# A change to a kernel

A Trainium2 kernel in Tile. Each change is traced through the code before it is run; then its result is given, and at the end why.

## The inputs

From the reference program:

~~~python
D_MODEL = 1024
BATCH = 1
SEQ = 128
DEPTH = 1
DEC_BATCH = 1
DEC_SEQ = 2048
PAST_LEN = 128
GRID_W = 64
EPS = 1e-6
A_WIDTH = D_MODEL // 2
A_HEADS = 4
A_DV = A_WIDTH // A_HEADS
A_KWIDTH = A_WIDTH // 2
A_DK = A_KWIDTH // A_HEADS
A_RANK = 16
A_TAU = 16.0
A_CHUNK = 64
B_WIDTH = D_MODEL // 4
B_KSIZE = 31
C_WIDTH = D_MODEL // 4
C_HEADS = 4
C_HEAD_DIM = C_WIDTH // C_HEADS
C_CHUNK = 128
MIX_WIDTH = A_WIDTH + B_WIDTH + C_WIDTH
D_FF = 4 * D_MODEL
N_MOD = 6
IN_SPLITS = (
    A_KWIDTH,
    2 * A_KWIDTH,
    2 * A_KWIDTH + A_WIDTH,
    2 * A_KWIDTH + 2 * A_WIDTH,
    2 * A_KWIDTH + 2 * A_WIDTH + 2 * A_RANK,
    2 * A_KWIDTH + 2 * A_WIDTH + 2 * A_RANK + 2 * B_WIDTH,
)
IN_WIDTH = 2 * A_KWIDTH + 2 * A_WIDTH + 2 * A_RANK + 2 * B_WIDTH + 2 * C_WIDTH
kernel_name = "hybrid_gla_conformer_gmlp_diffusion_step"
_drawn_inputs = setup_inputs
def setup_inputs(seed: int = 0) -> dict:
    key = jax.random.key(seed)
    ks = jax.random.split(key, 32)
    f32 = jnp.float32
    L = DEPTH
    def nrm(k, shape, scale):
        return jax.random.normal(k, shape, f32) * scale
    return {
        "x_prompt": nrm(ks[0], (BATCH, SEQ, D_MODEL), 1.0),
        "x_sample": nrm(ks[1], (DEC_BATCH, DEC_SEQ, D_MODEL), 1.0),
        "c": nrm(ks[2], (DEC_BATCH, D_MODEL), 1.0),
        "state_gla": nrm(ks[3], (DEC_BATCH, DEPTH, 2, A_HEADS, A_DK, A_DV), 1.0),
        "c_ctx": nrm(ks[4], (D_MODEL,), 1.0),
        "w_mod": nrm(ks[5], (L, D_MODEL, N_MOD * D_MODEL), 0.5 * D_MODEL ** -0.5),
        "b_mod": nrm(ks[6], (L, N_MOD * D_MODEL), 0.05),
        "norm1_g": 1.0 + nrm(ks[7], (L, D_MODEL), 0.05),
        "w_in": nrm(ks[8], (L, D_MODEL, IN_WIDTH), D_MODEL ** -0.5),
        "w_a_gate": nrm(ks[9], (L, 2, A_RANK, A_KWIDTH), A_RANK ** -0.5),
        "b_a_gate": nrm(ks[10], (L, 2, A_KWIDTH), 0.5),
        "a_norm_g": 1.0 + nrm(ks[11], (L, A_DV), 0.05),
        "w_dw": nrm(ks[12], (L, B_KSIZE, 1, B_WIDTH), B_KSIZE ** -0.5),
        "b_ln_g": 1.0 + nrm(ks[13], (L, B_WIDTH), 0.05),
        "b_ln_b": nrm(ks[14], (L, B_WIDTH), 0.05),
        "c_ln_g": 1.0 + nrm(ks[15], (L, C_WIDTH), 0.05),
        "c_ln_b": nrm(ks[16], (L, C_WIDTH), 0.05),
        "w_s": nrm(ks[17], (L, C_HEADS, C_CHUNK, C_CHUNK), C_CHUNK ** -0.5),
        "b_s": 1.0 + nrm(ks[18], (L, C_HEADS, C_CHUNK), 0.1),
        "w_out": nrm(ks[19], (L, MIX_WIDTH, D_MODEL), MIX_WIDTH ** -0.5),
        "norm2_g": 1.0 + nrm(ks[20], (L, D_MODEL), 0.05),
        "w_ff1": nrm(ks[21], (L, D_MODEL, D_FF), D_MODEL ** -0.5),
        "w_ff2": nrm(ks[22], (L, D_FF, D_MODEL), D_FF ** -0.5),
        "final_g": 1.0 + nrm(ks[23], (D_MODEL,), 0.05),
    }
def setup_inputs(seed=0):
    import zlib
    import numpy as np
    out = dict(_drawn_inputs(seed))
    spreads = {}
    factors = {'state_gla': 8.0,
     'a_norm_g': 6.779,
     'b_ln_g': 8.0,
     'b_ln_b': 8.0,
     'c_ln_g': 8.0,
     'c_ln_b': 8.0,
     'b_s': 5.139,
     'norm2_g': 4.658}
    for name, (base, spread) in spreads.items():
        noise = np.random.default_rng([zlib.crc32(name.encode()), seed]).standard_normal(out[name].shape)
        drawn = base * np.exp(spread * noise) if base else spread * noise
        out[name] = __import__('jax').numpy.asarray(drawn.astype(out[name].dtype))
    for name, factor in factors.items():
        out[name] = (out[name] * factor).astype(out[name].dtype)
    return out
~~~

## The kernel

This version passes the check below. Parts that the changes do not touch are left out, as marked.

~~~python
import itertools
from contextlib import ExitStack
import concourse.bass as bass
import concourse.tile as tile
from concourse import mybir
from concourse.masks import make_identity
from concourse._compat import with_exitstack
F32 = mybir.dt.float32
F32R = mybir.dt.float32r
U32 = mybir.dt.uint32
AF = mybir.ActivationFunctionType
ALU = mybir.AluOpType
# ... lines 13 to 15 left out
P = 128
D = 1024
KD = D // P
NT = 17
NTOK = NT * P
H = 4
DK = 64
DV = 128
CH = 64
W_CONV = 31
# ... lines 26 to 28 left out
EPS = 1e-6
# ... lines 30 to 42 left out
):
    nc = tc.nc
    V, S, G, T = nc.vector, nc.scalar, nc.gpsimd, nc.tensor
    ld = nc.sync
    st = nc.gpsimd
# ... lines 48 to 51 left out
    def act(out, in_, func, scale=1.0, bias=0.0, **kw):
        S.activation(out=out, in_=in_, func=func, scale=scale, bias=bias, **kw)
    def stt(out, in0, scalar, in1, op0, op1):
        V.scalar_tensor_tensor(out=out, in0=in0, scalar=scalar, in1=in1, op0=op0, op1=op1)
    dram = ctx.enter_context(tc.tile_pool(name="dram", bufs=1, space=DRAM))
    hT_d = [dram.tile([P, 2, KD, P], F32R, name=f"hT_d{t}") for t in range(NT)]
    qd_d = [dram.tile([P, 512], F32, name=f"qd_d{t}") for t in range(NT)]
    oi_d = [dram.tile([P, 512], F32, name=f"oi_d{t}") for t in range(NT)]
    ss_d = [dram.tile([P, 512], F32, name=f"ss_d{n}") for n in range(2 * NT)]
    mix_d = [dram.tile([P, KD, P], F32, name=f"mix_d{t}") for t in range(NT)]
    x1_d = [dram.tile([P, D], F32, name=f"x1_d{t}") for t in range(NT)]
    mod_d = dram.tile([2, 4096], F32, name="mod_d")
    h2_d = [dram.tile([P, 2, KD, P], F32R, name=f"h2_d{t}") for t in range(NT)]
    const = ctx.enter_context(tc.tile_pool(name="const", bufs=1))
    ident = const.tile([P, P], F32, name="ident")
    make_identity(nc, ident)
    dec = const.tile([P, NT, H, 2], F32, name="dec")
# ... lines 69 to 72 left out
    def raw():
        return rawp.tile([P, D], F32, tag="raw", name="raw", bufs=3)
    def xp_tile():
        return rawp.tile([P, 1536], F32, tag="xp", name="xp", bufs=3)
    def cacc():
        return rawp.tile([P, D], F32, tag="cacc", name="cacc", bufs=1)
    def zbank():
# ... lines 80 to 85 stand in the diff
    def gelu2(out, ps, tmp):
        act(tmp, ps, AF.Square)
        stt(tmp, tmp, GELU_A, ps, ALU.add, ALU.mult)
        act(tmp, tmp, AF.Tanh, scale=GELU_S)
        stt(out, tmp, 1.0, ps, ALU.add, ALU.mult)
    def fm_cols(pool, vec, n, name):
        t_ = pool.tile([P, n], F32, name=name)
        ld.dma_start(out=t_, in_=vec.rearrange("(k p) -> p k", p=P), allow_slow_non_contiguous=True)
        return t_
    def split(hi, lo, src):
# ... lines 96 to 104 stand in the diff
        sb = p1.enter_context(tc.tile_pool(name="sb1", bufs=2))
        cs = cp.tile([16, P], F32, name="cs")
        ld.dma_start(out=cs[0:8], in_=c_ctx.rearrange("(k p) -> k p", p=P))
        ld.dma_start(out=cs[8:16], in_=c[0].rearrange("(k p) -> k p", p=P))
        sg0 = cp.tile([16, P], F32, name="sg0")
        first = S.activation(out=sg0, in_=cs, func=AF.Tanh, scale=0.5)
        with tc.issue_after(first.ins):
            S.preload_act_table_set("natural_log_exp_and_others")
# ... lines 113 to 119 stand in the diff
            xt = xp_tile()[:, 0:D]
            ld.dma_start(out=xt, in_=x_rows(t))
            xn = xp_tile()[:, 0:D]
            ssq = sb.tile([P, 1], F32, name="ssq", bufs=4)
            act(xn, xt, AF.Square, accum_out=ssq)
            rstd_of(ssq, ssq, D)
            V.tensor_scalar(xn, xt, ssq, None, op0=ALU.mult)
            return xn
        xn0 = prep_load(0)
        bm = cp.tile([2, 2 * D], F32, name="bm")
        ld.dma_start(out=bm, in_=b_mod[0:1, 0:2 * D].broadcast_to([2, 2 * D]))
        g1 = fm_cols(cp, norm1_g[0], KD, "g1")
        pm = [zbank() for _ in range(4)]
        for k in range(KD):
            for hf_ in range(2):
# ... lines 135 to 148 stand in the diff
        V.tensor_copy(out=sh1, in_=pcv[:, 0])
        for cd in range(2):
            stt(s1[:, cd, :], pcv[:, 1, cd, :], 1.0, g1, ALU.add, ALU.mult)
        wh, wl = [], []
        rlr = cp.tile([P, KD, 32], F32, name="rlr")
        ld.dma_start(out=rlr, in_=w_in[0, :, C_LR:C_LR + 32].rearrange("(k p) n -> p k n", p=P))
# ... lines 155 to 165 left out
        wg = cp.tile([P, H, 2, DK], F32R, name="wg")
        wgf = sb.tile([P, H, 2, DK], F32, name="la")
# ... lines 168 to 175 left out
        wgh = sb.tile([P, H, 2, DK], F32R, name="la")
        S.copy(out=wgh, in_=wgf)
        V.tensor_tensor(out=wg, in0=wgf, in1=wgh.bitcast(F32), op=ALU.subtract)
        S.copy(out=wg[0:64], in_=wgh[0:64].bitcast(F32))
        S.copy(out=wg[96:97], in_=wgh[96:97].bitcast(F32))
        tri = [cp.tile([P, P], F32, name=f"tri{z}") for z in range(2)]
        msk = [cp.tile([P, H, CH], F32, name=f"msk{z}") for z in range(2)]
# ... lines 183 to 192 left out
        NB = 2
        lrT = [cp.tile([P, P], F32R, name=f"lrT{i}") for i in range(NB)]
        atm = [[cp.tile([P, H, CH], F32, name=f"atm{z}{i}") for i in range(NB)] for z in range(2)]
        abd = [cp.tile([P, H, P], F32, name=f"abd{i}") for i in range(NB)]
# ... lines 197 to 201 left out
        oneh = cp.tile([P, 2, 2], F32, name="oneh")
# ... lines 203 to 206 left out
        def mod_half(b, half):
            c0 = 2 * D + b * 512
            if half == 0:
                macc[0] = cacc().rearrange("p (c n) -> p c n", c=2)
            acc = macc[0]
            for kq in range(2):
                k0 = half * 4 + kq * 2
                wm = raw().rearrange("p (k n) -> p k n", k=2)
                ld.dma_start(out=wm, in_=w_mod[0, k0 * P:(k0 + 2) * P, c0:c0 + 512]
                             .rearrange("(k p) n -> p k n", p=P))
                for kk in range(2):
                    k = k0 + kk
                    for cd in range(2):
                        if k == 0:
                            V.tensor_scalar(acc[:, cd, :], wm[:, kk, :], sc[:, cd, k:k + 1], None, op0=ALU.mult)
                        else:
                            stt(acc[:, cd, :], wm[:, kk, :], sc[:, cd, k:k + 1], acc[:, cd, :], ALU.mult, ALU.add)
# ... lines 224 to 230 stand in the diff
                st.dma_start(out=mod_d[:, b * 512:(b + 1) * 512], in_=br)
        def new_ss():
            return sb.tile([P, 512], F32, name="ss", bufs=4)
        s_cur = new_ss()
# ... lines 235 to 348 stand in the diff
                    hs = slice(h * P, (h + 1) * P)
                    stt(nxt[0:64, hs], s_cur[0:64, hs], dec[0:64, t, h, cc:cc + 1], pd[0:64, hs], ALU.mult, ALU.add)
                if n == 0:
                    ctx_b = sb.tile([P, 512], F32, name="ctxb", bufs=1)
                    S.copy(out=ctx_b[64:128, :], in_=pd[64:128, :])
# ... lines 354 to 356 left out
                if n == 1:
                    for h in range(H):
                        hs = slice(h * P, (h + 1) * P)
# ... lines 360 to 367 left out
                    s_cur = new_ss()
                    ld.dma_start(out=s_cur[0:64, :].rearrange("k (h v) -> k h v", h=H),
                                 in_=state_gla[0, 0, 0].rearrange("h k v -> k h v"))
                elif n == 2 * NT - 1:
                    ld.dma_start(out=s_cur[64:128, :].rearrange("k (h v) -> k h v", h=H),
                                 in_=state_gla[0, 0, 1].rearrange("h k v -> k h v"))
                    st.dma_start(out=ss_d[n], in_=s_cur)
# ... lines 375 to 389 stand in the diff
        cp = p2.enter_context(tc.tile_pool(name="cp2", bufs=1))
        sb = p2.enter_context(tc.tile_pool(name="sb2", bufs=2))
        wh, wl, gh, gl = [], [], [], []
        for k in range(KD):
            rw = raw()
# ... lines 395 to 408 left out
        ang = fm_cols(cp, a_norm_g[0], 1, "ang")
        blg = fm_cols(const, b_ln_g[0], 2, "blg")
        blb = fm_cols(const, b_ln_b[0], 2, "blb")
        clg = fm_cols(cp, c_ln_g[0], 2, "clg")
        for v_ in (ang, blg, blb, clg):
            V.tensor_scalar(v_, v_, 0.5, None, op0=ALU.mult)
        wdr = cp.tile([W_CONV, 256], F32, name="wdr")
        ld.dma_start(out=wdr, in_=w_dw[0, :, 0, :])
# ... lines 417 to 430 stand in the diff
        bsr = cp.tile([1, H, P], F32, name="bsr")
        ld.dma_start(out=bsr, in_=b_s[0:1])
        one1 = cp.tile([1, 64], F32, name="one1")
        V.memset(one1, 1.0)
        tcn = cp.tile([P, 2, P], F32, name="tcn")
# ... lines 436 to 443 stand in the diff
            V.bn_stats(bst, in_)
            mv = const.tile([P, 3], F32, name="mv", bufs=2)
            V.bn_aggr(mv[:, 0:2], bst)
            rstd_of(mv[:, 1:2], mv[:, 1:2], 1, eps)
            stt(mv[:, 2:3], mv[:, 0:1], -1.0, mv[:, 1:2], ALU.mult, ALU.mult)
            act(out, in_, AF.Identity, scale=mv[:, 1:2], bias=mv[:, 2:3])
        class Conv:
# ... lines 451 to 459 left out
            def put(self, t, src):
                r = self.tiles.index(t) * P // self.rw
                n = P // self.rw
                for ct in range(2):
                    S.copy(out=self.xp[:, ct, r:r + n, PAD:PAD + self.rw],
                           in_=src[:, ct * P:(ct + 1) * P].rearrange("p (r w) -> p r w", r=n))
            def steps(self):
                nt = len(self.tiles) * P
                self.acc = cacc().rearrange("p (c n) -> p c n", c=2)
                def tap(ct, w):
                    o_ = self.acc[:, ct, 0:nt].rearrange("p (r w) -> p r w", r=self.nr)
                    i_ = self.xp[:, ct, :, w:w + self.rw]
                    if w == 0:
                        V.tensor_scalar(o_, i_, wd[:, ct, 0:1], None, op0=ALU.mult)
# ... lines 474 to 490 stand in the diff
                        p_ = pc[:, ct * P:(ct + 1) * P]
                        act(th[:, ct, :], p_, AF.Tanh, scale=blg[:, ct:ct + 1], bias=blb[:, ct:ct + 1])
# ... lines 493 to 503 stand in the diff
                if f is None:
                    return
                f()
        cgroups = [[0], [13, 14, 15, 16], [9, 10, 11, 12], [5, 6, 7, 8], [3, 4], [1, 2]]
        order = [0] + list(range(NT - 1, 0, -1))
# ... lines 509 to 564 stand in the diff
                        for h in range(H):
                            hs = slice(h * P, (h + 1) * P)
# ... lines 567 to 596 stand in the diff
    CF = 2
    WB = 14
    wp = ctx.enter_context(tc.tile_pool(name="wp3", bufs=1))
    hp = ctx.enter_context(tc.tile_pool(name="hp", bufs=1))
# ... lines 601 to 606 left out
        return sb.tile([P, D], dt, tag="ex", name="ex", bufs=2)
    def h2_block():
        return [hp.tile([P, KD, BLK], F32R, tag=f"h2{a}", name=f"h2{a}", bufs=3) for a in range(2)]
    def g2row(dst, cd):
        ld.dma_start(out=dst, in_=mod_d[cd:cd + 1, 3 * D:4 * D].broadcast_to([P, D]))
    h2 = {}
    with ExitStack() as p3:
        sb = p3.enter_context(tc.tile_pool(name="sb3", bufs=2))
        wh, wl = [], []
# ... lines 616 to 623 left out
        g1r = ytile()
        ld.dma_start(out=g1r, in_=mod_d[1:2, 0:D].broadcast_to([P, D]))
        g2 = fm_cols(sb, norm2_g[0], KD, "g2")
        sh2 = sb.tile([P, 2, KD], F32, name="sh2", bufs=1)
        s2 = sb.tile([P, 2, KD], F32, name="s2", bufs=1)
        for cd in range(2):
            ld.dma_start(out=sh2[:, cd, :], in_=mod_d[cd, D:2 * D].rearrange("(k p) -> p k", p=P),
                         allow_slow_non_contiguous=True)
# ... lines 632 to 637 stand in the diff
                if t == 0:
                    g1r = ytile()
                    ld.dma_start(out=g1r, in_=mod_d[0:1, 0:D].broadcast_to([P, D]))
                if grp is GA and j < 8:
                    run(pending, 20 if j < 7 else 1000)
                mt = ytile()
                ld.dma_start(out=mt, in_=mix_d[t].rearrange("p k t -> p (k t)"))
                mh, ml = xtile(F32R), xtile(F32R)
                split(mh, ml, mt)
# ... lines 647 to 686 stand in the diff
        if rows["cd"] != cd:
            rows["g2"] = cacc()
            g2row(rows["g2"], cd)
            rows["cd"] = cd
        x1 = raw()
        ld.dma_start(out=x1, in_=x1_d[t])
        V.tensor_tensor(out=y, in0=y, in1=rows["g2"], op=ALU.mult)
        V.tensor_tensor(out=x1, in0=x1, in1=y, op=ALU.add)
        ssq = sb.tile([P, 1], F32, name="ssq4", bufs=4)
        act(y, x1, AF.Square, accum_out=ssq)
        rstd_of(ssq, ssq, D)
        stt(y, x1, ssq, fgr, ALU.mult, ALU.mult)
        st.dma_start(out=y_rows(t), in_=y)
    rows = {"cd": None, "g2": None}
    fgr = sb.tile([P, D], F32, name="fgr", bufs=1)
    ld.dma_start(out=fgr, in_=final_g.unsqueeze(0).broadcast_to([P, D]))
# ... lines 703 to 712 left out
            rl = sb.tile([P, BLK], F32, name="rl", bufs=2)
# ... lines 714 to 737 left out
    for gi, grp in enumerate((GA, GB)):
# ... lines 739 to 770 left out
def kernel(**inputs):
# ... lines 772 to 778 left out
    for name in _INS:
        a = _np.ascontiguousarray(inputs[name])
        arrays[f"in_{name}_dram"] = a
        args.append(nc.dram_tensor(f"in_{name}_dram", a.shape, _mybir.dt.from_np(a.dtype), kind="ExternalInput").ap())
    for i, (shape, dtype) in enumerate(_OUTS):
        dt = _mybir.dt.from_np(_np.dtype(dtype))
        args.append(nc.dram_tensor(f"out_{i}_dram", shape, dt, kind="ExternalOutput").ap())
# ... lines 786 to 789 left out
~~~

## The check

Each version is built for the chip and then run in the instruction-level simulator with its race detector on. The run must end, and the outputs must be finite and agree with the reference within bounds. A version can fail by a data race, a semaphore race, a deadlock, NaN or inf, wrong values, a read of memory that it has not written, or a refusal by the build. The simulator fills memory that was never written with NaN and refuses most reads of bytes that still belong to an earlier tile. Tile gives a tile its slot at its first write; tiles of one tag take their slots in the order in which the code first writes them, while other ready work may be reordered; a deadlock over slots is found when the kernel is built. The race detector takes semaphore waits and drains, with what follows from them, as order. Queue order serves between TensorE's matmuls and transposes, except in the row-tile case below; on another engine it does not order a compute instruction's write after an earlier compute instruction's read, whatever the distance. It also counts as data races, when nothing orders them, two engines on one PSUM bank and 32-partition quadrant, reads included; two matmuls from different row tiles of one tiling mode into one bank and quadrant; and two Pool instructions in which different Q7 cores both read or both write the same 16 partitions, the cores being counted from each operand's start partition. A wait on an engine's compute instruction covers its earlier compute instructions. Most reads of SBUF or PSUM bytes last written under another tensor's name are refused, padding included.

## Change 1, to the kernel above

~~~diff
--- before.py
+++ after.py
@@ -80,6 +80,29 @@
         return psp.tile([P, 512], F32, tag="z", name="z", bufs=4)
     def gbank():
         return psp.tile([P, 512], F32, tag="g", name="g", bufs=4)
+    def mm(out, lhsT, rhs, start=True, stop=True):
+        tc.keep_in_program_order(T.matmul(out, lhsT, rhs, start=start, stop=stop))
+    def tr(out, in_, idn=None):
+        tc.keep_in_program_order(T.transpose(out, in_, ident if idn is None else idn))
+    def mm_units(cols, lhs, rhs, done):
+        box = []
+        def unit(k):
+            if k == 0:
+                box.append(zbank())
+            lh, ll = lhs(k)
+            rh, rl = rhs(k)
+            mm3(box[0][:, 0:cols], lh, ll, rh, rl, k == 0, k == KD - 1)
+            if k == KD - 1:
+                done(box[0])
+        return [lambda k=k: unit(k) for k in range(KD)]
+    def weave(units, items):
+        items = sorted(items, key=lambda it: it[0])
+        for i, u in enumerate(units):
+            while items and items[0][0] <= i:
+                items.pop(0)[1]()
+            u()
+        for _, f in items:
+            f()
     def rstd_of(out, ss, n, eps=EPS):
         V.tensor_scalar(out, ss, 1.0 / n, eps, op0=ALU.mult, op1=ALU.add)
         G.tensor_tensor(out=out, in0=out, in1=mhalf[:, 0:out.shape[-1]], op=ALU.pow)
@@ -96,9 +119,9 @@
         S.copy(out=hi, in_=src)
         V.tensor_tensor(out=lo, in0=src, in1=hi.bitcast(F32), op=ALU.subtract)
     def mm3(ps, lh, ll, rh, rl, first, last):
-        T.matmul(ps, lh, rh, start=first, stop=False)
-        T.matmul(ps, lh, rl, start=False, stop=False)
-        T.matmul(ps, ll, rh, start=False, stop=last)
+        mm(ps, lh, rh, first, False)
+        mm(ps, lh, rl, False, False)
+        mm(ps, ll, rh, False, last)
     with ExitStack() as p1:
         wp = p1.enter_context(tc.tile_pool(name="wp1", bufs=1))
         cp = p1.enter_context(tc.tile_pool(name="cp1", bufs=1))
@@ -113,7 +136,7 @@
         V.tensor_scalar(sg0, sg0, 0.5, 0.5, op0=ALU.mult, op1=ALU.add)
         V.tensor_tensor(out=sg0, in0=sg0, in1=cs, op=ALU.mult)
         pc = gbank()
-        T.transpose(pc[:, 0:16], sg0, ident[0:16, 0:16])
+        tr(pc[:, 0:16], sg0, ident[0:16, 0:16])
         sc = cp.tile([P, 2, KD], F32, name="sc")
         V.tensor_copy(out=sc.rearrange("p c k -> p (c k)"), in_=pc[:, 0:16])
         def prep_load(t):
@@ -135,14 +158,13 @@
                 wm = raw()
                 ld.dma_start(out=wm, in_=w_mod[0, k * P:(k + 1) * P, hf_ * D:(hf_ + 1) * D])
                 for q in range(2):
-                    T.matmul(pm[2 * hf_ + q][0:2, :], sc[:, :, k], wm[:, q * 512:(q + 1) * 512],
-                             start=k == 0, stop=k == KD - 1)
+                    mm(pm[2 * hf_ + q][0:2, :], sc[:, :, k], wm[:, q * 512:(q + 1) * 512], k == 0, k == KD - 1)
         for q in range(4):
             V.tensor_tensor(out=bm[:, q * 512:(q + 1) * 512], in0=pm[q][0:2, :], in1=bm[:, q * 512:(q + 1) * 512],
                             op=ALU.add)
         pc = gbank()
         for o in range(16):
-            T.transpose(pc[:, 2 * o:2 * o + 2], bm[:, o * P:(o + 1) * P], ident[0:2, 0:2])
+            tr(pc[:, 2 * o:2 * o + 2], bm[:, o * P:(o + 1) * P], ident[0:2, 0:2])
         sh1 = cp.tile([P, 2, KD], F32, name="sh1")
         s1 = cp.tile([P, 2, KD], F32, name="s1")
         pcv = pc[:, 0:32].rearrange("p (a k c) -> p a c k", a=2, c=2)
@@ -224,7 +246,7 @@
             if half == 1:
                 pr = gbank()
                 for cd in range(2):
-                    T.matmul(pr[0:2, :], oneh[:, cd, :], acc[:, cd, :], start=cd == 0, stop=cd == 1)
+                    mm(pr[0:2, :], oneh[:, cd, :], acc[:, cd, :], cd == 0, cd == 1)
                 br = sb.tile([2, 512], F32, name="br", bufs=1)
                 ld.dma_start(out=br, in_=b_mod[0:1, c0:c0 + 512].broadcast_to([2, 512]))
                 V.tensor_tensor(out=br, in0=pr[0:2, :], in1=br, op=ALU.add)
@@ -235,114 +257,122 @@
         V.memset(s_cur[0:64, :], 0.0)
         s_prev = None
         ctx_b = None
-        def prep(t, xn):
+        def prep(t, xn, pos):
             cd = 0 if t == 0 else 1
             hf = sb.tile([P, KD, P], F32, name="hf", bufs=1)
             hT = sb.tile([P, 2, KD, P], F32R, name="hT", bufs=3)
-            for kh in range(2):
+            def half(kh):
                 pt = gbank()
                 for kk in range(4):
                     k = kh * 4 + kk
-                    T.transpose(pt[:, kk * P:(kk + 1) * P], xn[:, k * P:(k + 1) * P], ident)
+                    tr(pt[:, kk * P:(kk + 1) * P], xn[:, k * P:(k + 1) * P])
                 for kk in range(4):
                     k = kh * 4 + kk
                     act(hf[:, k, :], pt[:, kk * P:(kk + 1) * P], AF.Identity, scale=s1[:, cd, k:k + 1],
                         bias=sh1[:, cd, k:k + 1])
                 ks = slice(kh * 4, kh * 4 + 4)
                 split(hT[:, 0, ks], hT[:, 1, ks], hf[:, ks])
-            st.dma_start(out=hT_d[t], in_=hT)
-            return hT
-        hT_next = prep(0, xn0)
-        for t in range(NT):
-            hT = hT_next
-            if t + 1 < NT:
-                hT_next = prep(t + 1, prep_load(t + 1))
+                if kh == 1:
+                    st.dma_start(out=hT_d[t], in_=hT)
+            return hT, [(pos[0], lambda: half(0)), (pos[1], lambda: half(1))]
+        def gla1(t):
             i = t % NB
-            pz = zbank()
-            for k in range(KD):
-                mm3(pz, hT[:, 0, k], hT[:, 1, k], wh[k][:, 0:512], wl[k][:, 0:512], k == 0, k == KD - 1)
-            qk = sb.tile([P, 2, H, 2, DK], F32, name="qk", bufs=1)
-            for a in range(2):
-                src = pz[:, a * 256:(a + 1) * 256].rearrange("p (h k) -> p h k", h=H).unsqueeze(2) \
-                    .broadcast_to([P, H, 2, DK])
-                if a == 0:
-                    S.mul(qk[:, 0], src, DK ** -0.5)
-                else:
-                    S.copy(out=qk[:, 1], in_=src)
-            plr = [zbank() for _ in range(2)]
-            for half in range(2):
-                w0 = 512 + half * 272
-                for k in range(KD):
-                    mm3(plr[half][:, 0:272], hT[:, 0, k], hT[:, 1, k], wh[k][:, w0:w0 + 272], wl[k][:, w0:w0 + 272],
-                        k == 0, k == KD - 1)
+            hT = hTs.pop(t)
+            w = {}
+            def lhs(k):
+                return hT[:, 0, k], hT[:, 1, k]
+            def cols(c0, n):
+                return lambda k: (wh[k][:, c0:c0 + n], wl[k][:, c0:c0 + n])
             lr = sb.tile([P, 32], F32, name="lr")
             v_sb = sb.tile([P, 512], F32, name="v_sb", bufs=2)
-            for half in range(2):
-                V.tensor_copy(out=lr[:, half * 16:(half + 1) * 16], in_=plr[half][:, 256:272])
-                S.copy(out=v_sb[:, half * 256:(half + 1) * 256], in_=plr[half][:, 0:256])
-            pt = gbank()
-            T.transpose(pt[0:32, 0:P], lr, ident)
-            lt = lrT[i]
-            S.copy(out=lt[0:32, :], in_=pt[0:32, 0:P])
-            V.tensor_tensor(out=lt[32:64, :], in0=pt[0:32, 0:P], in1=lt[0:32, :].bitcast(F32), op=ALU.subtract)
-            S.copy(out=lt[64:96, :], in_=lt[0:32, :].bitcast(F32))
-            pl = gbank()
-            T.matmul(pl, lt[0:98, :], wg[0:98].rearrange("p h z k -> p (h z k)"), start=True, stop=True)
-            la = sb.tile([P, H, 2, DK], F32, name="la")
-            laf = la.rearrange("p h z k -> p (h z k)")
-            act(laf, pl, AF.Abs)
-            act(laf, laf, AF.Exp, scale=-1.0)
-            act(laf, laf, AF.Ln, bias=1.0)
-            stt(laf, pl, 0.0, laf, ALU.min, ALU.subtract)
-            pb = gbank()
-            pbv = pb.rearrange("p (h t) -> p h t", h=H)
-            for h in range(H):
+            def v_done(half):
+                def f(pz):
+                    V.tensor_copy(out=lr[:, half * 16:(half + 1) * 16], in_=pz[:, 256:272])
+                    S.copy(out=v_sb[:, half * 256:(half + 1) * 256], in_=pz[:, 0:256])
+                return f
+            def qk_done(pz):
+                qk = w["qk"] = sb.tile([P, 2, H, 2, DK], F32, name="qk", bufs=1)
+                for a in (1, 0):
+                    src = pz[:, a * 256:(a + 1) * 256].rearrange("p (h k) -> p h k", h=H).unsqueeze(2)                         .broadcast_to([P, H, 2, DK])
+                    if a == 0:
+                        S.mul(qk[:, 0], src, DK ** -0.5)
+                    else:
+                        S.copy(out=qk[:, 1], in_=src)
+            units = mm_units(272, lhs, cols(512, 272), v_done(0)) + mm_units(272, lhs, cols(784, 272), v_done(1))                 + mm_units(512, lhs, cols(0, 512), qk_done)
+            def lr_t():
+                pt = gbank()
+                tr(pt[0:32, 0:P], lr)
+                lt = lrT[i]
+                S.copy(out=lt[0:32, :], in_=pt[0:32, 0:P])
+                V.tensor_tensor(out=lt[32:64, :], in0=pt[0:32, 0:P], in1=lt[0:32, :].bitcast(F32), op=ALU.subtract)
+                S.copy(out=lt[64:96, :], in_=lt[0:32, :].bitcast(F32))
+            def logits():
+                pl = gbank()
+                mm(pl, lrT[i][0:98, :], wg[0:98].rearrange("p h z k -> p (h z k)"))
+                la = w["la"] = sb.tile([P, H, 2, DK], F32, name="la")
+                laf = la.rearrange("p h z k -> p (h z k)")
+                act(laf, pl, AF.Abs)
+                act(laf, laf, AF.Exp, scale=-1.0)
+                act(laf, laf, AF.Ln, bias=1.0)
+                stt(laf, pl, 0.0, laf, ALU.min, ALU.subtract)
+            def cumsum():
+                la = w["la"]
+                pb = gbank()
+                pbv = pb.rearrange("p (h t) -> p h t", h=H)
+                for h in range(H):
+                    for z in range(2):
+                        mm(pbv[z * 64:(z + 1) * 64, h, :], la[:, h, z, :], tri[z])
+                qd = w["qd"] = sb.tile([P, H, P], F32, name="qd", bufs=2)
+                kd = w["kd"] = sb.tile([P, H, P], F32, name="kd", bufs=2)
+                ke = w["ke"] = sb.tile([P, H, P], F32, name="ke", bufs=1)
+                bl = sb.tile([P, H, 2], F32, name="bl")
+                pbc = pb.rearrange("p (h c t) -> p h c t", h=H, c=2)
+                V.tensor_copy(out=bl[0:64], in_=pbc[0:64, :, :, CH - 1])
+                V.tensor_copy(out=bl[64:128], in_=pbc[64:128, :, :, 0])
+                act(kd, pbv, AF.Exp, scale=-1.0)
+                act(qd, pbv, AF.Exp)
+                V.tensor_tensor(out=ke.rearrange("p h (c t) -> p (h c) t", c=2),
+                                in0=bl.rearrange("p h c -> p (h c)").unsqueeze(2).broadcast_to([P, 8, CH]),
+                                in1=pb.rearrange("p (a t) -> p a t", a=8), op=ALU.subtract)
+                act(dec[:, t], bl, AF.Exp)
+                act(ke, ke, AF.Exp)
+            def decayed():
+                pq = [gbank().rearrange("p (h t) -> p h t", h=H) for _ in range(2)]
+                for a in (1, 0):
+                    for h in range(H):
+                        tr(pq[a][:, h, :], w["qk"][:, a, h].rearrange("p z k -> p (z k)"))
+                qd, kd, ke = w["qd"], w["kd"], w["ke"]
+                V.tensor_tensor(out=kd, in0=kd, in1=pq[1], op=ALU.mult)
+                V.tensor_tensor(out=ke, in0=ke, in1=pq[1], op=ALU.mult)
+                V.tensor_tensor(out=qd, in0=qd, in1=pq[0], op=ALU.mult)
+                st.dma_start(out=qd_d[t], in_=qd.rearrange("p h t -> p (h t)"))
+            def attn():
+                qd, kd = w["qd"], w["kd"]
                 for z in range(2):
-                    T.matmul(pbv[z * 64:(z + 1) * 64, h, :], la[:, h, z, :], tri[z], start=True, stop=True)
-            qd = sb.tile([P, H, P], F32, name="qd", bufs=2)
-            kd = sb.tile([P, H, P], F32, name="kd", bufs=2)
-            ke = sb.tile([P, H, P], F32, name="ke", bufs=1)
-            bl = sb.tile([P, H, 2], F32, name="bl")
-            pbc = pb.rearrange("p (h c t) -> p h c t", h=H, c=2)
-            V.tensor_copy(out=bl[0:64], in_=pbc[0:64, :, :, CH - 1])
-            V.tensor_copy(out=bl[64:128], in_=pbc[64:128, :, :, 0])
-            act(kd, pbv, AF.Exp, scale=-1.0)
-            act(qd, pbv, AF.Exp)
-            V.tensor_tensor(out=ke.rearrange("p h (c t) -> p (h c) t", c=2),
-                            in0=bl.rearrange("p h c -> p (h c)").unsqueeze(2).broadcast_to([P, 8, CH]),
-                            in1=pb.rearrange("p (a t) -> p a t", a=8), op=ALU.subtract)
-            act(dec[:, t], bl, AF.Exp)
-            act(ke, ke, AF.Exp)
-            pq = [gbank().rearrange("p (h t) -> p h t", h=H) for _ in range(2)]
-            for a in (1, 0):
-                for h in range(H):
-                    T.transpose(pq[a][:, h, :], qk[:, a, h].rearrange("p z k -> p (z k)"), ident)
-            V.tensor_tensor(out=kd, in0=kd, in1=pq[1], op=ALU.mult)
-            V.tensor_tensor(out=qd, in0=qd, in1=pq[0], op=ALU.mult)
-            V.tensor_tensor(out=ke, in0=ke, in1=pq[1], op=ALU.mult)
-            st.dma_start(out=qd_d[t], in_=qd.rearrange("p h t -> p (h t)"))
-            for z in range(2):
-                pa = gbank().rearrange("p (h t) -> p h t", t=CH)
-                zz = slice(z * 64, (z + 1) * 64)
-                for h in range(H):
-                    for cc in range(2):
-                        cs_ = slice(cc * CH, (cc + 1) * CH)
-                        T.matmul(pa[cs_, h, :], kd[zz, h, cs_], qd[zz, h, cs_], start=True, stop=True)
-                V.copy_predicated(atm[z][i], msk[z].bitcast(U32), pa[:, 0:H, :])
-            for cc in range(2):
-                cs_ = slice(cc * CH, (cc + 1) * CH)
-                G.tensor_tensor(out=abd[i][cs_, :, cs_], in0=atm[0][i][cs_], in1=atm[1][i][cs_], op=ALU.add)
-            pk = gbank()
-            for h in range(H):
-                T.transpose(pk[:, h * P:(h + 1) * P], ke[:, h, :], ident)
-            kT = sb.tile([P, 512], F32, name="kT", bufs=1)
-            S.copy(out=kT, in_=pk)
-            for cc in range(2):
+                    pa = gbank().rearrange("p (h t) -> p h t", t=CH)
+                    zz = slice(z * 64, (z + 1) * 64)
+                    for h in range(H):
+                        for cc in range(2):
+                            cs_ = slice(cc * CH, (cc + 1) * CH)
+                            mm(pa[cs_, h, :], kd[zz, h, cs_], qd[zz, h, cs_])
+                    V.copy_predicated(atm[z][i], msk[z].bitcast(U32), pa[:, 0:H, :])
+                for cc in range(2):
+                    cs_ = slice(cc * CH, (cc + 1) * CH)
+                    G.tensor_tensor(out=abd[i][cs_, :, cs_], in0=atm[0][i][cs_], in1=atm[1][i][cs_], op=ALU.add)
+            def ke_t():
+                pk = gbank()
+                for h in range(H):
+                    tr(pk[:, h * P:(h + 1) * P], w["ke"][:, h, :])
+                kT = w["kT"] = sb.tile([P, 512], F32, name="kT", bufs=1)
+                S.copy(out=kT, in_=pk)
+            def state(cc):
+                nonlocal s_cur, s_prev, ctx_b
+                kT = w["kT"]
                 cs_ = slice(cc * CH, (cc + 1) * CH)
                 pd = gbank()
                 for h in range(H):
                     hs = slice(h * P, (h + 1) * P)
-                    T.matmul(pd[:, hs], kT[cs_, hs], v_sb[cs_, hs], start=True, stop=True)
+                    mm(pd[:, hs], kT[cs_, hs], v_sb[cs_, hs])
                 n = 2 * t + cc
                 nxt = new_ss()
                 for h in range(H):
@@ -375,15 +405,33 @@
                 else:
                     s_prev = s_cur
                     s_cur = nxt
-            po = gbank()
-            for h in range(H):
-                T.matmul(po[:, h * DV:(h + 1) * DV], abd[i][:, h, :], v_sb[:, h * DV:(h + 1) * DV],
-                         start=True, stop=True)
-            oi = sb.tile([P, 512], F32, name="oi", bufs=1)
-            S.copy(out=oi, in_=po)
-            st.dma_start(out=oi_d[t], in_=oi)
-            if t >= 1:
-                mod_half((t - 1) // 2, (t - 1) % 2)
+            def intra():
+                po = gbank()
+                for h in range(H):
+                    mm(po[:, h * DV:(h + 1) * DV], abd[i][:, h, :], v_sb[:, h * DV:(h + 1) * DV])
+                oi = sb.tile([P, 512], F32, name="oi", bufs=1)
+                S.copy(out=oi, in_=po)
+                st.dma_start(out=oi_d[t], in_=oi)
+                if t >= 1:
+                    mod_half((t - 1) // 2, (t - 1) % 2)
+            early = [(18, lr_t), (21, logits)]
+            late = [(0, cumsum), (2, decayed), (10, attn), (13, ke_t), (17, lambda: state(0)),
+                    (19, lambda: state(1)), (22, intra)]
+            return units, early, late
+        hTs = {}
+        hTs[0], first = prep(0, xn0, (0, 0))
+        for _, f in first:
+            f()
+        late = []
+        for t in range(NT):
+            pre = []
+            if t + 1 < NT:
+                hTs[t + 1], pre = prep(t + 1, prep_load(t + 1), (5, 8))
+            units, early, nxt_late = gla1(t)
+            weave(units, late + pre + early)
+            late = nxt_late
+        for _, f in late:
+            f()
     with ExitStack() as p2:
         wa = p2.enter_context(tc.tile_pool(name="wp2a", bufs=1))
         wb = p2.enter_context(tc.tile_pool(name="wp2b", bufs=1))
@@ -417,14 +465,14 @@
         wd = const.tile([P, 2, W_CONV], F32, name="wd")
         for ct in range(2):
             pt = gbank()
-            T.transpose(pt[:, 0:W_CONV], wdr[:, ct * P:(ct + 1) * P], ident[0:W_CONV, 0:W_CONV])
+            tr(pt[:, 0:W_CONV], wdr[:, ct * P:(ct + 1) * P], ident[0:W_CONV, 0:W_CONV])
             V.tensor_scalar(wd[:, ct, :], pt[:, 0:W_CONV], 0.5, None, op0=ALU.mult)
         wsr = sb.tile([P, H, P], F32, name="sg")
         ld.dma_start(out=wsr, in_=w_s[0].rearrange("h p q -> p h q"))
         wsT = cp.tile([P, H, P], F32, name="wsT")
         pt = gbank()
         for h in range(H):
-            T.transpose(pt[:, h * P:(h + 1) * P], wsr[:, h, :], ident)
+            tr(pt[:, h * P:(h + 1) * P], wsr[:, h, :])
         V.tensor_copy(out=wsT.rearrange("p h q -> p (h q)"), in_=pt)
         cbr = sb.tile([P, 256], F32, name="cbr", bufs=1)
         ld.dma_start(out=cbr, in_=c_ln_b[0:1, :].broadcast_to([P, 256]))
@@ -436,8 +484,8 @@
         pt = gbank()
         for h in range(H):
             o_ = pt[(h % 2) * 64:(h % 2 + 1) * 64, (h // 2) * P:(h // 2 + 1) * P]
-            T.matmul(o_, cbr[:, h * 64:(h + 1) * 64], wsT[:, h, :], start=True, stop=False)
-            T.matmul(o_, one1, bsr[:, h, :], start=False, stop=True)
+            mm(o_, cbr[:, h * 64:(h + 1) * 64], wsT[:, h, :], True, False)
+            mm(o_, one1, bsr[:, h, :], False, True)
         V.tensor_scalar(tcn.rearrange("p a b -> p (a b)"), pt[:, 0:256], 0.5, None, op0=ALU.mult)
         def normalize(out, in_, eps):
             bst = const.tile([P, 6], F32, name="bst", bufs=2)
@@ -474,17 +522,21 @@
                     else:
                         stt(o_, i_, wd[:, ct, w:w + 1], o_, ALU.mult, ALU.add)
                 def norm(j):
-                    t = self.tiles[j]
                     js = slice(j * P, (j + 1) * P)
                     pc = gbank()
                     for ct in range(2):
-                        T.transpose(pc[:, ct * P:(ct + 1) * P], self.acc[:, ct, js], ident)
+                        tr(pc[:, ct * P:(ct + 1) * P], self.acc[:, ct, js])
                     tmp = raw()
                     yb = tmp[:, 0:256]
                     normalize(yb, pc[:, 0:256], EPS)
+                    self.tmp[j] = tmp
+                def silu(j):
+                    t = self.tiles[j]
+                    tmp = self.tmp[j]
+                    yb = tmp[:, 0:256]
                     pc = gbank()
                     for ct in range(2):
-                        T.transpose(pc[:, ct * P:(ct + 1) * P], yb[:, ct * P:(ct + 1) * P], ident)
+                        tr(pc[:, ct * P:(ct + 1) * P], yb[:, ct * P:(ct + 1) * P])
                     ob = tmp[:, 256:512].rearrange("p (c n) -> p c n", c=2)
                     th = tmp[:, 512:768].rearrange("p (c n) -> p c n", c=2)
                     for ct in range(2):
@@ -493,11 +545,17 @@
                         act(ob[:, ct, :], p_, AF.Identity, scale=blg[:, ct:ct + 1], bias=blb[:, ct:ct + 1])
                     stt(ob, th, 1.0, ob, ALU.add, ALU.mult)
                     st.dma_start(out=mix_d[t][:, 4:6, :], in_=ob)
+                self.tmp = {}
                 for w in range(W_CONV):
                     for ct in range(2):
                         yield lambda ct=ct, w=w: tap(ct, w)
+                for _ in range(3):
+                    yield lambda: None
                 for j in range(len(self.tiles)):
                     yield lambda j=j: norm(j)
+                    for _ in range(3):
+                        yield lambda: None
+                    yield lambda j=j: silu(j)
         def run(steps, n):
             for _ in range(n):
                 f = next(steps, None)
@@ -509,56 +567,38 @@
         conv = None
         pending = iter(())
         r_next = None
-        for t in order:
+        def attn2(t):
+            nonlocal conv
             hT = sb.tile([P, 2, KD, P], F32R, name="hT2", bufs=3)
             st.dma_start(out=hT, in_=hT_d[t])
-            if conv is None or t not in conv.tiles:
-                conv = Conv([g for g in cgroups if t in g][0])
-            pz = zbank()
-            for k in range(KD):
-                mm3(pz, hT[:, 0, k], hT[:, 1, k], wh[k][:, 0:512], wl[k][:, 0:512], k == 0, k == KD - 1)
-            ag = sb.tile([P, 256], F32, name="ag")
-            act(ag, pz[:, 256:512], AF.Tanh, scale=0.5)
-            stt(ag, ag, 1.0, pz[:, 0:256], ALU.add, ALU.mult)
-            pt = gbank()
-            for ct in range(2):
-                T.transpose(pt[:, ct * P:(ct + 1) * P], ag[:, ct * P:(ct + 1) * P], ident)
-            conv.put(t, pt)
-            run(pending, 6)
-            pz = zbank()
-            for k in range(KD):
-                mm3(pz, hT[:, 0, k], hT[:, 1, k], wh[k][:, 512:1024], wl[k][:, 512:1024], k == 0, k == KD - 1)
-            uv = sb.tile([P, 512], F32, name="uv")
-            gelu2(uv, pz, uv)
-            normalize(uv[:, 256:512], uv[:, 256:512], 4 * EPS)
-            pg = gbank()
-            for h in range(H):
-                T.matmul(pg[(h % 2) * 64:(h % 2 + 1) * 64, (h // 2) * P:(h // 2 + 1) * P],
-                         uv[:, 256 + h * 64:256 + (h + 1) * 64], wsT[:, h, :], start=True, stop=True)
-            pu = gbank()
-            for ct in range(2):
-                T.transpose(pu[:, ct * P:(ct + 1) * P], uv[:, ct * P:(ct + 1) * P], ident)
-            oc = sb.tile([P, 2, P], F32, name="oc")
-            for ct in range(2):
-                stt(oc[:, ct, :], pg[:, ct * P:(ct + 1) * P], clg[:, ct:ct + 1], tcn[:, ct, :], ALU.mult, ALU.add)
-            V.tensor_tensor(out=oc, in0=oc, in1=pu[:, 0:256].rearrange("p (c n) -> p c n", c=2), op=ALU.mult)
-            st.dma_start(out=mix_d[t][:, 6:8, :], in_=oc)
-            run(pending, 6)
-            pz = zbank()
-            for k in range(KD):
-                mm3(pz, hT[:, 0, k], hT[:, 1, k], gh[k], gl[k], k == 0, k == KD - 1)
+            w = {}
+            def lhs(k):
+                return hT[:, 0, k], hT[:, 1, k]
             sg = sb.tile([P, 512], F32, name="sg")
-            act(sg, pz, AF.Tanh, scale=0.5)
-            stt(sg, sg, 1.0, pz, ALU.add, ALU.mult)
+            def g_done(pz):
+                act(sg, pz, AF.Tanh, scale=0.5)
+                stt(sg, sg, 1.0, pz, ALU.add, ALU.mult)
+            def uv_done(pz):
+                uv = w["uv"] = sb.tile([P, 512], F32, name="uv")
+                gelu2(uv, pz, uv)
+                normalize(uv[:, 256:512], uv[:, 256:512], 4 * EPS)
+            def glu_done(pz):
+                ag = w["ag"] = sb.tile([P, 256], F32, name="ag")
+                act(ag, pz[:, 256:512], AF.Tanh, scale=0.5)
+                stt(ag, ag, 1.0, pz[:, 0:256], ALU.add, ALU.mult)
+            units = mm_units(512, lhs, lambda k: (gh[k], gl[k]), g_done)                 + mm_units(512, lhs, lambda k: (wh[k][:, 512:1024], wl[k][:, 512:1024]), uv_done)                 + mm_units(512, lhs, lambda k: (wh[k][:, 0:512], wl[k][:, 0:512]), glu_done)
             qd = sb.tile([P, H, P], F32, name="qd2")
             ld.dma_start(out=qd.rearrange("p h t -> p (h t)"), in_=qd_d[t])
             oi = sb.tile([P, 512], F32, name="oi2")
             ld.dma_start(out=oi, in_=oi_d[t])
-            po = gbank()
+            rs = {}
             for cc in (1, 0):
+                rs[cc] = sb.tile([P, 512], F32, name="r", bufs=4)
+                ld.dma_start(out=rs[cc], in_=ss_d[2 * t + cc])
+            def scan(cc):
+                nonlocal r_next
                 n = 2 * t + cc
-                r = sb.tile([P, 512], F32, name="r", bufs=4)
-                ld.dma_start(out=r, in_=ss_d[n])
+                r = rs[cc]
                 if t > 0:
                     if r_next is not None:
                         tn, cn = (n + 1) // 2, (n + 1) % 2
@@ -567,30 +607,66 @@
                             stt(r[64:128, hs], r_next[64:128, hs], dec[64:128, tn, h, cn:cn + 1], r[64:128, hs],
                                 ALU.mult, ALU.add)
                     r_next = r
+                if "po" not in w:
+                    w["po"] = gbank()
                 cs_ = slice(cc * CH, (cc + 1) * CH)
                 for h in range(H):
                     hs = slice(h * P, (h + 1) * P)
-                    T.matmul(po[cs_, hs], qd[:, h, cs_], r[:, hs], start=True, stop=True)
-            V.tensor_tensor(out=oi, in0=oi, in1=po, op=ALU.add)
-            osq = sb.tile([P, 512], F32, name="osq", bufs=1)
-            s4 = sb.tile([P, H], F32, name="s4")
-            for h in range(H):
-                hs = slice(h * P, (h + 1) * P)
-                act(osq[:, hs], oi[:, hs], AF.Square, accum_out=s4[:, h:h + 1])
-            rstd_of(s4, s4, DV)
-            for h in range(H):
-                hs = slice(h * P, (h + 1) * P)
-                S.mul(osq[:, hs], oi[:, hs], s4[:, h:h + 1])
-            V.tensor_tensor(out=oi, in0=osq, in1=sg, op=ALU.mult)
-            pt = gbank()
-            for h in range(H):
-                T.transpose(pt[:, h * P:(h + 1) * P], oi[:, h * P:(h + 1) * P], ident)
-            oa = sb.tile([P, 512], F32, name="oa", bufs=1)
-            S.mul(oa, pt, ang[:, 0:1])
-            st.dma_start(out=mix_d[t][:, 0:4, :], in_=oa.rearrange("p (h t) -> p h t", h=H))
-            run(pending, 6)
-            if t == conv.tiles[0]:
-                pending = itertools.chain(pending, conv.steps())
+                    mm(w["po"][cs_, hs], qd[:, h, cs_], r[:, hs])
+            def o_norm():
+                scan(1)
+                scan(0)
+                V.tensor_tensor(out=oi, in0=oi, in1=w["po"], op=ALU.add)
+                osq = sb.tile([P, 512], F32, name="osq", bufs=1)
+                s4 = sb.tile([P, H], F32, name="s4")
+                for h in range(H):
+                    hs = slice(h * P, (h + 1) * P)
+                    act(osq[:, hs], oi[:, hs], AF.Square, accum_out=s4[:, h:h + 1])
+                rstd_of(s4, s4, DV)
+                for h in range(H):
+                    hs = slice(h * P, (h + 1) * P)
+                    S.mul(osq[:, hs], oi[:, hs], s4[:, h:h + 1])
+                V.tensor_tensor(out=oi, in0=osq, in1=sg, op=ALU.mult)
+            def o_t():
+                pt = gbank()
+                for h in range(H):
+                    tr(pt[:, h * P:(h + 1) * P], oi[:, h * P:(h + 1) * P])
+                oa = sb.tile([P, 512], F32, name="oa", bufs=1)
+                S.mul(oa, pt, ang[:, 0:1])
+                st.dma_start(out=mix_d[t][:, 0:4, :], in_=oa.rearrange("p (h t) -> p h t", h=H))
+            def gate():
+                uv = w["uv"]
+                pg = gbank()
+                for h in range(H):
+                    mm(pg[(h % 2) * 64:(h % 2 + 1) * 64, (h // 2) * P:(h // 2 + 1) * P],
+                       uv[:, 256 + h * 64:256 + (h + 1) * 64], wsT[:, h, :])
+                pu = gbank()
+                for ct in range(2):
+                    tr(pu[:, ct * P:(ct + 1) * P], uv[:, ct * P:(ct + 1) * P])
+                oc = sb.tile([P, 2, P], F32, name="oc")
+                for ct in range(2):
+                    stt(oc[:, ct, :], pg[:, ct * P:(ct + 1) * P], clg[:, ct:ct + 1], tcn[:, ct, :],
+                        ALU.mult, ALU.add)
+                V.tensor_tensor(out=oc, in0=oc, in1=pu[:, 0:256].rearrange("p (c n) -> p c n", c=2), op=ALU.mult)
+                st.dma_start(out=mix_d[t][:, 6:8, :], in_=oc)
+            def conv_in():
+                nonlocal conv, pending
+                if conv is None or t not in conv.tiles:
+                    conv = Conv([g for g in cgroups if t in g][0])
+                pt = gbank()
+                for ct in range(2):
+                    tr(pt[:, ct * P:(ct + 1) * P], w["ag"][:, ct * P:(ct + 1) * P])
+                conv.put(t, pt)
+                if t == conv.tiles[0]:
+                    pending = itertools.chain(pending, conv.steps())
+            return units, [(3, o_norm), (18, o_t)], [(0, gate), (3, conv_in)]
+        late = []
+        for t in order:
+            units, early, nxt_late = attn2(t)
+            weave(units, late + early + [(p_, lambda: run(pending, 1)) for p_ in range(0, 24)])
+            late = nxt_late
+        for _, f in late:
+            f()
     GA, GB = list(range(16, 7, -1)), list(range(7, -1, -1))
     BLK = 3 * P
     NF = DFF // P
@@ -632,6 +708,7 @@
             ld.dma_start(out=s2[:, cd, :], in_=mod_d[cd, 2 * D:3 * D].rearrange("(k p) -> p k", p=P),
                          allow_slow_non_contiguous=True)
             stt(s2[:, cd, :], s2[:, cd, :], 1.0, g2, ALU.add, ALU.mult)
+        late3, hs2 = [], {}
         for grp in (GA, GB):
             for j, t in enumerate(grp):
                 cd = 0 if t == 0 else 1
@@ -647,40 +724,51 @@
                 x1 = ytile()
                 ld.dma_start(out=x1, in_=x_rows(t))
                 tmp = ytile()
+                def done(half, tmp=tmp, x1=x1, g1r=g1r, t=t):
+                    def f(pz):
+                        fs = slice(half * 512, (half + 1) * 512)
+                        V.tensor_tensor(out=tmp[:, fs], in0=pz, in1=g1r[:, fs], op=ALU.mult)
+                        V.tensor_tensor(out=x1[:, fs], in0=tmp[:, fs], in1=x1[:, fs], op=ALU.add)
+                        if half == 1:
+                            st.dma_start(out=x1_d[t], in_=x1)
+                            ssq = sb.tile([P, 1], F32, name="ssq3", bufs=2)
+                            act(tmp, x1, AF.Square, accum_out=ssq)
+                            rstd_of(ssq, ssq, D)
+                            V.tensor_scalar(tmp, x1, ssq, None, op0=ALU.mult)
+                    return f
+                units = []
                 for half in range(2):
                     fs = slice(half * 512, (half + 1) * 512)
-                    pz = zbank()
-                    for k in range(KD):
-                        ks = slice(k * P, (k + 1) * P)
-                        mm3(pz, mh[:, ks], ml[:, ks], wh[k][:, fs], wl[k][:, fs], k == 0, k == KD - 1)
-                    V.tensor_tensor(out=tmp[:, fs], in0=pz, in1=g1r[:, fs], op=ALU.mult)
-                    V.tensor_tensor(out=x1[:, fs], in0=tmp[:, fs], in1=x1[:, fs], op=ALU.add)
-                st.dma_start(out=x1_d[t], in_=x1)
-                ssq = sb.tile([P, 1], F32, name="ssq3", bufs=2)
-                act(tmp, x1, AF.Square, accum_out=ssq)
-                rstd_of(ssq, ssq, D)
-                V.tensor_scalar(tmp, x1, ssq, None, op0=ALU.mult)
-                hf = tmp.rearrange("p (k t) -> p k t", k=KD)
-                for kq in range(2):
+                    units += mm_units(512, lambda k: (mh[:, k * P:(k + 1) * P], ml[:, k * P:(k + 1) * P]),
+                                      lambda k, fs=fs: (wh[k][:, fs], wl[k][:, fs]), done(half))
+                def h2_half(kq, tmp=tmp, t=t, j=j, grp=grp, cd=cd):
                     pt = gbank()
                     for kk in range(4):
                         k = kq * 4 + kk
-                        T.transpose(pt[:, kk * P:(kk + 1) * P], tmp[:, k * P:(k + 1) * P], ident)
+                        tr(pt[:, kk * P:(kk + 1) * P], tmp[:, k * P:(k + 1) * P])
+                    hf = tmp.rearrange("p (k t) -> p k t", k=KD)
                     for kk in range(4):
                         k = kq * 4 + kk
                         act(hf[:, k, :], pt[:, kk * P:(kk + 1) * P], AF.Identity, scale=s2[:, cd, k:k + 1],
                             bias=sh2[:, cd, k:k + 1])
-                if grp is GA:
-                    if j % 3 == 0:
-                        h2[0, j // 3] = h2_block()
-                    b_ = h2[0, j // 3]
-                    js = slice(j % 3 * P, (j % 3 + 1) * P)
-                    split(b_[0][:, :, js], b_[1][:, :, js], hf)
-                else:
-                    hs2 = [raw().bitcast(F32R).rearrange("p (k t) -> p k t", k=KD) for _ in range(2)]
-                    split(hs2[0], hs2[1], hf)
-                    for a in range(2):
-                        st.dma_start(out=h2_d[t][:, a], in_=hs2[a])
+                    ks = slice(kq * 4, kq * 4 + 4)
+                    if grp is GA:
+                        if j % 3 == 0 and kq == 0:
+                            h2[0, j // 3] = h2_block()
+                        b_ = h2[0, j // 3]
+                        js = slice(j % 3 * P, (j % 3 + 1) * P)
+                        split(b_[0][:, ks, js], b_[1][:, ks, js], hf[:, ks])
+                    else:
+                        if kq == 0:
+                            hs2[t] = [raw().bitcast(F32R).rearrange("p (k t) -> p k t", k=KD) for _ in range(2)]
+                        split(hs2[t][0][:, ks], hs2[t][1][:, ks], hf[:, ks])
+                        if kq == 1:
+                            for a in range(2):
+                                st.dma_start(out=h2_d[t][:, a], in_=hs2[t][a])
+                weave(units, late3)
+                late3 = [(9, lambda f=h2_half: f(0)), (12, lambda f=h2_half: f(1))]
+        for _, f in late3:
+            f()
     sb = ctx.enter_context(tc.tile_pool(name="sb4", bufs=2))
     def epilogue(t, y):
         cd = 0 if t == 0 else 1
~~~

### Trace

1. The diff, hunk by hunk.
 - Helpers: `mm`, `tr` (both through `tc.keep_in_program_order`), `mm_units` (8 units per projection, one `z` bank from unit 0 to `done`) and `weave` (runs an item before unit i once its key is <= i).
 - `mm3` and the setup transposes and matmuls go through `mm` and `tr`, with the same operands and flags.
 - Phase 1: `prep` returns two deferred halves (`hf`, `hT`, `g` banks). `gla1` yields 24 units plus early and late items (`lr`, `v_sb`, `qk`, `la`, `qd`, `kd`, `ke`, `kT`, `pd`, `po`, `abd`).
 - Phase 2 setup: transposes and the `tcn` matmuls are rewrapped.
 - `Conv.steps`: `norm` is split into `norm` and `silu`, with the `raw` tile kept in `self.tmp[j]` and empty steps added.
 - Phase 2 body: `attn2` reorders the projections to g, uv, glu. `o_norm`, `o_t`, `gate` and `conv_in` are woven in (`sg`, `uv`, `ag`, `oi2`, `qd2`, `r`, `po`).
 - Phase 3: the projections become units, and `h2_half` is deferred to the next token tile (`ytile`, `h2`, `hs2`).

2. Helpers. `lambda k=k: unit(k)` binds k, and `box` is fresh per `mm_units` call. `zbank()` comes at k = 0 and `done(box[0])` follows the last matmul at k = 7, so g-type projection 0 closes in unit 7, projection 1 in unit 15 and projection 2 in unit 23. The three matmuls of `mm3` carry start only on the first when k = 0 and stop only on the last when k = 7. The accumulation groups are unchanged, one per bank. What `tc.keep_in_program_order` does inside the builder is not printed and the Trainium skill does not say; nothing is rested on it.

3. Phase 1 ordering, t = 0. `prep(0, ...)` runs both halves at once. Then `hTs[1]` is prepared with keys 5 and 8, and `gla1(0)` gives units 0-7 `v_done(0)`, 8-15 `v_done(1)`, 16-23 `qk_done`. Does `lr_t` at 18 read both halves of `lr`? `lr[:, 0:16]` is written in unit 7 and `lr[:, 16:32]` in unit 15, so yes. `logits` at 21 reads `lrT[i]`, written at 18. `late` is empty on this trip.

4. Phase 1, a middle trip, t = 5: the items come in the order cumsum(4) at 0, decayed(4) at 2, half 0 at 5, half 1 at 8, attn(4) at 10, ke_t(4) at 13, state at 17, `lr_t`(5) at 18, state at 19, `logits`(5) at 21, intra(4) at 22. Can `qk` with `bufs=1` be overwritten early? `qk`(4) is read at 2 and `qk`(5) is first written after unit 23. `v_sb` has 2 slots: `v_sb`(4) is read until 22 of trip 5, while `v_sb`(5) takes the other slot at unit 7; `v_sb`(6) comes in trip 6. `ke` and `kT` (one slot each) are written and last read within the same trip. These hold.

5. Phase 1, `g` banks and the end. `decayed` has two banks open, first writing `pq[1]`, then `pq[0]`, and reads both in the same item; `attn` uses two in turn. With four slots, each item's readers follow in that item and need no later matmul, so no cycle appears. After t = 16, `for _, f in late: f()` drains the last trip, inside `p1`. The states run in order n = 0..33, as before. `mod_half` keeps its order through `intra`. Lines inside `state` that are not printed are left alone.

6. Conv split. `self.tmp[j] = tmp` is written in `norm(j)` and read in `silu(j)` four steps later; `self.tmp = {}` runs before the first yield. Only one `raw` tile is live between them out of three. `pending` is re-read by each `run(pending, 1)` lambda, so the rebinding in `conv_in` takes effect.

7. Phase 2, first trip, t = 0. `late` is empty, so the items are `(3, o_norm)`, `(18, o_t)` and 24 conv steps. The units are 0-7 for g with `g_done`, 8-15 for uv, 16-23 for glu. Who writes `sg` before `o_norm` reads it? The tile is made by `sg = sb.tile([P, 512], F32, name="sg")`, which writes nothing. Its only writers are in `g_done`: `act(sg, pz, AF.Tanh, scale=0.5)` and `stt(sg, sg, 1.0, pz, ALU.add, ALU.mult)`.

8. The weave by hand: i = 0, 1, 2 run g units k = 0, 1, 2. At i = 3, `items[0][0] <= i` holds for key 3, so `o_norm` is called before unit 3. It traces `scan(1)`, `scan(0)`, the add of `po`, the squares, `rstd_of`, the `S.mul` and then `V.tensor_tensor(out=oi, in0=osq, in1=sg, op=ALU.mult)`. At that point only three of eight k steps are issued; `g_done` is called from unit 7. The read of `sg` therefore stands in the code before any write of this tile.

9. Could dependency tracking turn the read into one that waits for `g_done`? The dependencies come from access history in code order: the earlier read has no producer, and the later `act` becomes a write after that read. Nothing makes the multiply wait for a value not yet recorded. In the replaced code `act(sg, pz, ...)` and its `stt` stood before the multiply, so this order is newly lost.

10. What would the read see? `sg` is a fresh tile on every trip, and its tag, with 2 buffers, is shared with `wsr`, also `name="sg"`. The tile has no written bytes, so the slot is either never written or still carries `wsr` or an earlier tile's `sg`. Both count as a read of memory not written under this tile. A builder that ties the slot to the first write could instead object or stall while scheduling, since the read would need a slot that only the later write brings; that is the competing form of the same fault. It recurs on all 17 trips of `order`.

11. Remaining phase 2 items: `gate` at 0 of the next trip reads `uv` from unit 15, `conv_in` at 3 reads `ag` from unit 23, and `o_t` at 18 reads `oi` after `o_norm`. All have their producers ahead. The `po` bank is filled by both scans before its read.

12. Phase 3. `done` and `h2_half` bind `tmp`, `x1`, `g1r`, `t`, `j`, `grp` and `cd` as defaults, and `late3` binds `f=h2_half`. Half 0 transposes columns 0-511 of `tmp` and writes back only those, so half 1 still finds 512-1023 intact. The `ytile` slot count is in omitted lines and is not guessed.

13. Weighing: the read of `sg` at item key 3, four units before `g_done` completes at unit 7, is fixed by the code order and met on the first trip of phase 2 on every schedule. The forecast is a failure as a read of memory never written, with a build stall or refusal over the slotless tile as the lesser possibility.

Verdict before the run: it reads memory that it has not written, or goes out of bounds (chance of passing: 3 in 100).

### Result

The version read memory that it had not written, or went out of bounds.

~~~text
RuntimeError: Attempt to read data for sbuf tensor sg_4706 (id: 462) accessed memory that's potentially conflicting with
  - hf_4015 (line 262, id: 370)
~~~

## Trying a fix

Steps 7, 8 and 10 found this fault: `sg_4706` (id 462) is the `sg` that `o_norm` reads before `g_done`, and its bytes still belong to phase 1's `hf_4015` (id 370, line 262). The repair must put `o_norm` after unit 7; key 8 is the first that does.

~~~diff
--- before.py
+++ after.py
@@ -660,5 +660,5 @@
                 if t == conv.tiles[0]:
                     pending = itertools.chain(pending, conv.steps())
-            return units, [(3, o_norm), (18, o_t)], [(0, gate), (3, conv_in)]
+            return units, [(8, o_norm), (18, o_t)], [(0, gate), (3, conv_in)]
         late = []
         for t in order:
~~~

Key 8 calls `o_norm` before unit 8, after unit 7 has recorded both writes of `sg`, and `o_t` at 18 still follows. The `po` bank opens and is read within the same item, and four `r` slots still cover two trips. The main risk is hidden in phase 3: `tmp` now lives into the next tile beside the next `x1`, `tmp` and `g1r`, and the slot count of `ytile` is in left-out lines. A pass is the likelier outcome. Chance of passing: 80 in 100.

The patched version passed the check.

The run confirms that key 8 puts the read of `sg` behind its writes, and the deferred `tmp` of phase 3 passed too; the patched version was not run on a chip. The patch cures the fault, with more order than needed: "must put `o_norm` after unit 7" is too strong, since only the multiply reads `sg`. The scans and norms give up their place ahead of unit 3. By the code, splitting off the multiply alone would keep it.

## Why change 1 failed

The deciding rule comes from the check: most reads must follow a write of the same tile, and may not touch bytes that still belong to an earlier tile. Naming a tile writes nothing, and for a read Tile records a dependency on a write only if that write already stands ahead of it in the code. Before the change, straight-line code protected these lines: the gate's activation and its `stt` stood ahead of the multiply. By the code a chip would be harmed too (not run): the multiply would take stale bytes as the gate and send them through `o_t` to `mix_d`.

The trace in hindsight. Steps 7 and 8 decided it, and they hold. Step 10 is false in "either never written or still carries `wsr` or an earlier tile's `sg`": the bytes were those of a phase 1 tile. Step 13 repeats this as "a read of memory never written"; the tile was unwritten, but the bytes were another tile's. The result settles the doubt in steps 10 and 13 over a stall or refusal at build: the program was built and the read was refused in the run. Step 12 left the `ytile` slot count to left-out lines, and step 2 left `keep_in_program_order` open; neither bore on the fault, and the patched version passed with both unchanged.

To carry over. When straight-line code is cut into items woven between matmul units, list for each item the tiles it reads and check that their writer is called earlier: a unit of the same trip with a number below the item's key, an item called before it, or code that stands ahead of this trip's weave, earlier trips included. Start with the first trip.
